# A change to a kernel

A Trainium2 kernel in raw Bass. Each change is traced through the code before it is run; then its result is given, and at the end why.

## The inputs

From the reference program:

~~~python
D_MODEL = 1024
BATCH = 1
SEQ = 512
DEPTH = 2
DEC_BATCH = 1
DEC_SEQ = 32
PAST_LEN = 512
CHUNK = 64
N_RET_HEADS = 4
RET_DK = 128
RET_DV = 256
RET_ROPE_THETA = 10000.0
N_DIFF_HEADS = 8
DIFF_HD = 64
DIFF_ROT = DIFF_HD // 4
ROPE_THETA = 500000.0
Q_BLOCK = 128
D_FF = 2816
CONV_W = 3
EPS = 1e-6
RET_QK = N_RET_HEADS * RET_DK
RET_V = N_RET_HEADS * RET_DV
DIFF_W = N_DIFF_HEADS * 2 * DIFF_HD
SPLITS = (RET_QK, RET_QK, RET_V, RET_V, DIFF_W, DIFF_W, DIFF_W, D_MODEL, D_MODEL)
IN_W = sum(SPLITS)
kernel_name = 'hybrid_retention_diffattn_streaming_step'
_drawn_inputs = setup_inputs
def setup_inputs(seed: int = 0) -> dict:
    key = jax.random.key(seed)
    ks = jax.random.split(key, 24)
    def nrm(k, shape, scale):
        return jax.random.normal(k, shape, jnp.float32) * scale
    return {
        'x_prompt': nrm(ks[0], (BATCH, SEQ, D_MODEL), 1.0),
        'x_sample': nrm(ks[1], (DEC_BATCH, DEC_SEQ, D_MODEL), 1.0),
        'cache_k': nrm(ks[2], (DEPTH, DEC_BATCH, PAST_LEN, N_DIFF_HEADS, 2 * DIFF_HD), 1.0),
        'cache_v': nrm(ks[3], (DEPTH, DEC_BATCH, PAST_LEN, N_DIFF_HEADS, 2 * DIFF_HD), 1.0),
        'state_ret': nrm(ks[4], (DEPTH, DEC_BATCH, N_RET_HEADS, RET_DK, RET_DV), 0.5),
        'state_conv': nrm(ks[5], (DEPTH, DEC_BATCH, CONV_W - 1, 2 * D_FF), 1.0),
        'norm1_g': 1.0 + nrm(ks[6], (DEPTH, D_MODEL), 0.05),
        'w_in': nrm(ks[7], (DEPTH, D_MODEL, IN_W), D_MODEL ** -0.5),
        'ret_norm_g': 1.0 + nrm(ks[8], (DEPTH, RET_DV), 0.05),
        'q_norm_g': 1.0 + nrm(ks[9], (DEPTH, DIFF_HD), 0.05),
        'k_norm_g': 1.0 + nrm(ks[10], (DEPTH, DIFF_HD), 0.05),
        'lambda_q1': nrm(ks[11], (DEPTH, DIFF_HD), 0.1),
        'lambda_k1': nrm(ks[12], (DEPTH, DIFF_HD), 0.1),
        'lambda_q2': nrm(ks[13], (DEPTH, DIFF_HD), 0.1),
        'lambda_k2': nrm(ks[14], (DEPTH, DIFF_HD), 0.1),
        'diff_norm_g': 1.0 + nrm(ks[15], (DEPTH, 2 * DIFF_HD), 0.05),
        'w_branch_a': nrm(ks[16], (DEPTH, RET_V, D_MODEL), RET_V ** -0.5),
        'w_branch_b': nrm(ks[17], (DEPTH, DIFF_W, D_MODEL), DIFF_W ** -0.5),
        'w_out': nrm(ks[18], (DEPTH, D_MODEL, D_MODEL), D_MODEL ** -0.5),
        'norm2_g': 1.0 + nrm(ks[19], (DEPTH, D_MODEL), 0.05),
        'w_up': nrm(ks[20], (DEPTH, D_MODEL, 2 * D_FF), D_MODEL ** -0.5),
        'conv_w': nrm(ks[21], (DEPTH, CONV_W, 2 * D_FF), CONV_W ** -0.5),
        'conv_b': nrm(ks[22], (DEPTH, 2 * D_FF), 0.02),
        'w_down': nrm(ks[23], (DEPTH, D_FF, D_MODEL), D_FF ** -0.5),
    }
def setup_inputs(seed=0):
    import zlib
    import numpy as np
    out = dict(_drawn_inputs(seed))
    spreads = {}
    factors = {'conv_b': 2.787}
    for name, (base, spread) in spreads.items():
        noise = np.random.default_rng([zlib.crc32(name.encode()), seed]).standard_normal(out[name].shape)
        drawn = base * np.exp(spread * noise) if base else spread * noise
        out[name] = __import__('jax').numpy.asarray(drawn.astype(out[name].dtype))
    for name, factor in factors.items():
        out[name] = (out[name] * factor).astype(out[name].dtype)
    return out
~~~

## The kernel

This version passes the check below. Parts that the changes do not touch are left out, as marked.

~~~python
from contextlib import ExitStack, contextmanager
import numpy as np
import concourse.bass as bass
from concourse import mybir
F32 = mybir.dt.float32
F32R = mybir.dt.float32r
ALU = mybir.AluOpType
ACT = mybir.ActivationFunctionType
AX = mybir.AxisListType.X
ds = bass.ds
P = 128
DEPTH = 2
D_MODEL = 1024
SEQ = 512
DEC = 32
PAST = 512
TOK = SEQ + DEC
# ... lines 18 to 20 left out
ROWS = [P] * NT + [DEC]
RET_HEADS, RET_DK, RET_DV = 4, 128, 256
DIFF_HEADS, DIFF_HD, DIFF_ROT = 8, 64, 16
# ... lines 24 to 62 left out
        np.eye(P, dtype=f), rc.reshape(P, -1), rs.reshape(P, -1), dc.reshape(P, -1), dsn.reshape(P, -1),
# ... lines 64 to 70 left out
        self.keys = {}
# ... lines 72 to 81 left out
class Stream:
# ... lines 83 to 109 left out
    def leave(self):
        if self.pending:
            self.settle()
# ... lines 113 to 116 left out
    def at(self, sem, key=None, k=None):
        if k is None:
            k = self.known.keys[(self.phase, sem, key)] if self.known else 1
        k = max(k, self.waited.get(sem, k))
        if sem in self.pending and k > self.waited[sem]:
            self.settle()
        self.waited[sem] = k
        self.pending.add(sem)
        if self.known is None:
            return self.handles(sem), 1
        c = self.known
        if self.phase == "P":
            return self.handles(sem), k
        value = c.per.get("P", {}).get(sem, 0) + k
        if self.phase == "end":
            return self.handles(sem), value + DEPTH * c.layer(sem)
        value += c.start(self.phase).get(sem, 0)
        if c.layer(sem):
            value = self.layer * c.layer(sem) + value
        each = c.per.get(self.phase, {}).get(sem, 0)
        if self.index is not None and each:
            value = self.index * each + value
        return self.handles(sem), value
    def own(self):
        sem, k = self.last or (self.step, self.here.get(self.step, 0))
        return self.at(sem, k=k)
    def up(self, sem, key=None, n=1):
        self.pending.clear()
        self.here[sem] = self.here.get(sem, 0) + n
        if key is not None:
            assert (self.phase, sem, key) not in self.seen.keys, (self.phase, sem, key)
            self.seen.keys[(self.phase, sem, key)] = self.here[sem]
        if n == 1:
            self.last = (sem, self.here[sem])
        return self.handles(sem), n
    def note(self, sem, key):
        self.seen.keys[(self.phase, sem, key)] = self.here[sem]
    def settle(self):
        self.e.sem_inc(self.handles("settled"), 1)
        self.pending.clear()
# ... lines 157 to 159 left out
def program(nc, A, known):
# ... lines 161 to 163 left out
    with ctx:
# ... lines 165 to 168 left out
        def sb(name, shape, dt=F32, stack=ctx):
            return stack.enter_context(nc.sbuf_tensor(name, shape, dt))
# ... lines 171 to 189 left out
        at = 0
# ... lines 191 to 203 left out
        par = sb("par", [P, DEPTH, NVEC + 12 * FT + 2 * DIFF_HD])
# ... lines 205 to 216 left out
        odif = sb("odif", [P, TILES, D_MODEL])
        sTs_x = sb("sTs", [DEC, DEC])
        qx = sb("qx", [P, DEC])
        mix = ExitStack()
        mer = sb("mer", [P, KC, TOK], F32, mix)
        base = ExitStack()
# ... lines 223 to 229 stand in the diff
            prob = sb("prob", [P, 2, 1024], F32, s)
            aT = sb("aT", [P, 2, SEQ], F32, s)
            rt = sb("rt", [P, 2, TILES * 4 * 8], F32, s)
            kc_n = sb("kc_n", [P, NT, HW], F32, s)
            vc_n = sb("vc_n", [P, NT, HW], F32, s)
            kcT = sb("kcT", [P, SEQ], F32, s)
# ... lines 236 to 240 left out
        with ExitStack() as s:
# ... lines 242 to 246 left out
            decay = sb("decay", [P, 2, SEQ], F32, s)
# ... lines 248 to 258 left out
            up = sb("up", [P, 2, 2, GP + 2], F32, s)
# ... lines 260 to 264 left out
        ps = ctx.enter_context(nc.psum_tensor("ps", [P, 4096], F32))
        BANK = dict(mm0=0, mm1=512, s0=1024, s0b=1536, s1=2048, s1b=2560, t=3072, o=3584)
# ... lines 267 to 271 left out
        def pv(bank, rows, n, off=0):
            return ps[0:rows, BANK[bank] + off:BANK[bank] + off + n]
# ... lines 274 to 294 left out
        def span(part):
            return slice(0, TOK) if part is None else slice(part * HALF, (part + 1) * HALF)
# ... lines 297 to 305 left out
        def sync_program(S):
# ... lines 307 to 318 left out
            e.dma_start(prob[:, :, 0:4 * DIFF_HD], A["lambdas"]).then_inc(*S.up("lambdas", "in", n=16))
            with S.layers() as l:
                for phase, _ in ORDER:
                    with S.body(phase) as i:
# ... lines 323 to 328 left out
                        if phase == "D":
                            for j, what in enumerate(us):
                                load_unit(phase, j, what)
                                if j == 1:
                                    e.wait_ge(*S.at("o_ready", k=0))
                                    e.wait_ge(*S.at("t_ready", k=0))
                                    e.wait_ge(*S.at("pool_step", k=0))
# ... lines 336 to 338 left out
                        elif phase == "R":
                            for j, what in enumerate(us):
# ... lines 341 to 349 left out
                                if j % 3 == 1 and j < 11:
                                    h = j // 3
                                    e.wait_ge(*(S.at("dve_free_s1", ("snew", h - 1)) if h else S.at("dve_free_s1", k=0)))
                                    if h % 2 == 0:
                                        e.dma_start(decay[:, :, :].rearrange("p h n -> p (h n)"),
                                                    A["tab_decay"][:, h * SEQ:(h + 2) * SEQ]).then_inc(*S.up("decay_in", ("d", h), n=16))
# ... lines 356 to 372 left out
        def pool_program(S):
# ... lines 374 to 383 left out
            def power(n, key, at=0):
                e.wait_ge(*S.at("dve_step", ("ms", key)))
                e.tensor_tensor(rstd[:, at:at + n], ms[:, at:at + n], mhalf[:, at:at + n], ALU.pow).then_inc(
                    *S.up("pool_step", ("rstd", key)))
# ... lines 388 to 391 left out
            S.prime("pool_step", 1)
            e.memset(mhalf[:, :], -0.5).then_inc(*S.up("pool_step"))
            e.memset(one[:, :], 1.0).then_inc(*S.up("pool_step", "one"))
            lo("P", 0)
            with S.layers() as l:
                with S.body("S"):
                    for s in ("mm_ready", "act_step", "dve_step", "cs_out"):
                        e.wait_ge(*S.at(s, k=0))
                    S.settle()
                    e.memset(rawq[:, NT, :], 0.0).then_inc(*S.up("pool_step", "zeroed"))
                    e.memset(rawk[:, NT, :], 0.0).then_inc(*S.up("pool_step"))
                    e.memset(odif[:, NT, :], 0.0).then_inc(*S.up("pool_step"))
# ... lines 404 to 413 stand in the diff
                    lo("D", 1)
                    power(20, "q")
                    lo("D", 2)
                    power(20, "k")
                    lo("D", 3)
                    lo("D", 4)
                with S.body("R"):
                    for j in range(1, UNITS["R"] + 1):
                        lo("R", j)
                        if j % 3 == 2:
                            h = j // 3
                            e.wait_ge(*S.at("dve_step", ("ms", "ret", h)))
                            e.tensor_tensor(rsr[:, :], msr[:, :], mhalf[:, 0:TILES], ALU.pow).then_inc(*S.up("pool_step", ("rstd", "ret", h)))
# ... lines 427 to 441 left out
        def pe_program(S):
# ... lines 443 to 459 left out
            def ready(ins, *keys):
                ins.then_inc(*S.up("mm_ready", keys[0]))
                for k in keys[1:]:
# ... lines 463 to 465 left out
            def t_tile(j, col, half, X, act=0, dve=0, bank=None, chunk=None, last=None):
# ... lines 467 to 479 left out
                keys = [("T", j, col, half)] + ([("end", j)] if (col and half if last is None else last) else [])
                ready(ins, *keys)
            def stats(bank):
# ... lines 483 to 487 left out
                blocks = [(m, m * P, (m + 1) * P) for m in range(NT)] + [(NT, SEQ - DEC, TOK), (NT, SEQ, TOK)]
# ... lines 489 to 491 left out
            def spread(bank, other):
# ... lines 493 to 495 left out
                for m in range(TILES):
                    r = ROWS[m]
                    ins = e.matmul(pv(bank, P, r, m * P), rs1[0:r, m:m + 1].broadcast_to([r, P]), ident[0:r, 0:r],
                                   start=True, stop=True)
                ins.then_inc(*S.up("s_ready", "spread"))
            def n_tile(j, m, X, XS, act=0, dve=0, chunk=None, bank=None):
# ... lines 502 to 514 left out
                else:
                    out = pv(bank, 2 * DEC, UC)
                    for c in range(KC):
                        st = XS[:, c, :, :].rearrange("p v s -> p (v s)")
                        e.matmul(out, st, whi[:, slot(S.phase, j), c * UC:(c + 1) * UC], start=(c == 0), stop=False)
                        ins = e.matmul(out, st, wlo[:, slot(S.phase, j), c * UC:(c + 1) * UC], start=False, stop=(c == KC - 1))
# ... lines 521 to 532 left out
            def feature_transposes(src, bank, key, act, dve):
                acquire(bank, act, dve)
                for m in range(TILES):
                    ins = e.transpose(pv(bank, P, ROWS[m], m * P), src(m), ident[0:ROWS[m], 0:ROWS[m]])
                ins.then_inc(*S.up("s_ready", key))
# ... lines 538 to 541 left out
            S.prime("s_ready", 1)
            e.wait_ge(*S.at("pool_step", "one"))
            with S.layers():
                with S.body("S"):
# ... lines 546 to 567 left out
                    for c in range(KC):
                        st = xs[:, c, :, :].rearrange("p v s -> p (v s)")
                        e.matmul(out, st, whi[:, 0, c * UC:(c + 1) * UC], start=(c == 0), stop=False)
                        ins = e.matmul(out, st, wlo[:, 0, c * UC:(c + 1) * UC], start=False, stop=(c == KC - 1))
                    ready(ins, ("N", 0, NT), ("end", 0))
                with S.body("D"):
# ... lines 574 to 577 left out
                        e.wait_ge(*S.at(f"cache_k{hh}", "in"))
                        acquire("t", act=1)
                        for c in range(NT):
                            ins = e.transpose(pv("t", P, P, c * P), kc_n[:, c, :], ident)
                        ins.then_inc(*S.up("t_ready", ("kc", hh)))
                    def queries(m):
                        if m == 1:
                            e.wait_ge(*S.at("tables", k=0))
                            e.wait_ge(*S.at("dve_step", ("rope", "q")))
                            for hh in range(2):
                                feature_transposes(lambda m: rawq[0:ROWS[m], m, hh * P:(hh + 1) * P], f"s{hh}", ("q", hh), 1, 2)
                    n_unit(1, hl1, xs, after=queries, last_bank="o")
                    cached_keys(0)
                    filled = [0, None]
                    def fill(n):
                        for kind, t, c in FILL[filled[0]:filled[0] + n]:
                            u = 2 if kind == "g" else 3
                            if (t, c) == (0, 0) and kind != "s":
                                e.wait_ge(*S.at("w_ready", k=u))
                            if c == 0:
                                filled[1] = mm_bank()
                                acquire(filled[1], act=1, dve=int(kind == "s"))
                            bank, s = filled[1], slot("D", u)
                            if kind == "g":
# ... lines 602 to 608 left out
                                keys = [("T", 2, t // 2, t % 2)] + ([("end", 2)] if t == 3 else [])
                            elif kind == "q":
# ... lines 611 to 616 left out
                                keys = [("N", 3, t)]
                            else:
                                out = pv(bank, 2 * DEC, UC)
                                st = xs[:, c, :, :].rearrange("p v s -> p (v s)")
                                e.matmul(out, st, whi[:, s, c * UC:(c + 1) * UC], start=(c == 0), stop=False)
                                ins = e.matmul(out, st, wlo[:, s, c * UC:(c + 1) * UC], start=False, stop=(c == KC - 1))
                                keys = [("N", 3, NT), ("end", 3)]
                            if c == KC - 1:
                                ready(ins, *keys)
                        filled[0] += n
                    fill(FILL_FIRST)
                    for hh in range(2):
                        if hh == 0:
                            e.wait_ge(*S.at("dve_step", ("rope", "k")))
                        feature_transposes(lambda m: rawk[0:ROWS[m], m, hh * P:(hh + 1) * P], f"s{hh}", ("k", hh), 1, 0)
                    steps = [(hh, ib) for hh in range(2) for ib in range(TILES)]
                    def scores(n):
                        hh, ib = steps[n]
                        bank = f"s{n % 2}"
                        if ib < NT:
                            acquire(bank, act=1)
                            if n == 0:
                                e.wait_ge(*S.at("act_free_s0", ("q", 0)))
                                e.wait_ge(*S.at("dve_free_s0", ("q1", 0)))
                                e.wait_ge(*S.at("act_free_s0", ("k", 0)))
                            if n == 5:
                                e.wait_ge(*S.at("dve_free_s1", ("q1", 1)))
# ... lines 644 to 656 stand in the diff
                    def weighted(n):
                        hh, ib = steps[n]
                        e.wait_ge(*S.at("dve_step", ("a", n)))
                        if ib < NT:
                            acquire("t", act=1)
                            for jb in range(ib + 1):
                                ins = e.transpose(pv("t", P, P, jb * P), prob[:, n % 2, jb * P:(jb + 1) * P], ident)
                            ins.then_inc(*S.up("t_ready", ("a", n)))
                        else:
                            acquire("t", act=2, dve=2)
                            S.settle()
                            for c in range(TILES):
                                ins = e.transpose(pv("t", ROWS[c], 2 * DEC, c * 2 * DEC),
                                                  prob[0:2 * DEC, n % 2, c * P:c * P + ROWS[c]], ident[0:2 * DEC, 0:2 * DEC])
                            ins.then_inc(*S.up("t_ready", ("a", n)))
                    def values(n):
# ... lines 673 to 682 left out
                        else:
# ... lines 684 to 686 left out
                            for c in range(TILES):
                                r = ROWS[c]
# ... lines 689 to 706 left out
                with S.body("R"):
                    start()
                    tile[0] = 0
                    for hh in range(RET_HEADS):
# ... lines 711 to 715 left out
                        for v in range(2):
                            feature_transposes(lambda m: rk[0:ROWS[m], m, v * P:(v + 1) * P], f"s{v}", ("qk", hh, v), 1, 0)
                        e.wait_ge(*S.at("w_ready", k=u + 2))
                        def rscores(jb):
                            n = SEQ - jb * P
                            if jb == 0:
                                e.wait_ge(*S.at("act_free_s0", ("qk", hh, 0)))
                                e.wait_ge(*S.at("act_free_s1", ("qk", hh, 1)))
# ... lines 724 to 727 left out
                            e.matmul(pv(bank, P, n, (jb % 2) * 512), krT[:, jb * P:(jb + 1) * P], qrT[:, jb * P:SEQ],
                                              start=True, stop=True).then_inc(*S.up("s_ready", ("ret", hh, jb)))
                        def outs(ib):
                            bank = "to"[ib % 2]
                            acquire(bank, act=1, dve=1)
                            e.wait_ge(*S.at(("dve_free_s0", "dve_free_s1")[ib // 2], ("sT", hh, ib)))
# ... lines 734 to 748 left out
                        S.settle()
                        e.matmul(pv("s0", DEC, DEC), krT[:, SEQ:TOK], qrT[:, SEQ:TOK], start=True, stop=True).then_inc(
                            *S.up("s_ready", ("rets", hh)))
# ... lines 752 to 756 left out
                        e.wait_ge(*S.at("dve_free_s0", ("sTs", hh)))
                        e.wait_ge(*S.at("sin_in", ("s", hh)))
                        S.settle()
# ... lines 760 to 768 left out
                        e.matmul(pv("s1", P, RET_DV), kz[0:DEC, NT, :], vr[0:DEC, NT, :], start=True, stop=True).then_inc(
                            *S.up("s_ready", ("snew", hh)))
                with S.body("M"):
# ... lines 772 to 779 left out
                    def ret_chunk(c):
                        if c == 0:
                            e.wait_ge(*S.at("act_step", k=0))
                        feature_transposes(lambda m: oret[0:ROWS[m], c, m, :], f"s{c % 2}", ("ret", c), 1, 1)
# ... lines 784 to 786 left out
                    def ret_ready(c, half):
                        if c == 0:
                            e.wait_ge(*S.at("dve_free_s1", ("lo", "ret", KC - 3)))
                        if c == KC - 2:
                            e.wait_ge(*S.at("dve_free_s0", ("lo", "ret", KC - 2)))
                        if c == KC - 1:
                            e.wait_ge(*S.at("dve_free_s1", ("lo", "ret", KC - 1)))
                    def dif_chunk(c):
                        if c in (0, 4):
                            e.wait_ge(*S.at("dve_step", ("odif", c // 4)))
                        feature_transposes(lambda m: odif[0:ROWS[m], m, c * P:(c + 1) * P], f"s{c % 2}", ("dif", c), 1, 1)
# ... lines 798 to 800 left out
                    def dif_ready(c, half):
                        if c == 0:
                            e.wait_ge(*S.at("dve_free_s1", ("lo", "dif", KC - 3)))
                        if c == KC - 2:
                            e.wait_ge(*S.at("dve_free_s0", ("lo", "dif", KC - 2)))
                        if c == KC - 1:
                            e.wait_ge(*S.at("dve_free_s1", ("lo", "dif", KC - 1)))
# ... lines 808 to 878 left out
        def act_program(S):
            e = S.e
            def hi(phase, j, part):
# ... lines 882 to 894 left out
                e.activation(whi[:, s, a:b], raw[:, s, a:b], ACT.Copy).then_inc(*S.up("hi_ready", ("hi", j, part)))
# ... lines 896 to 898 left out
            def rest_copy(bank, key, prev, scaled=True):
# ... lines 900 to 902 left out
                src = ps[DEC:2 * DEC, BANK[bank]:BANK[bank] + UC]
                e.activation(rest[:, :], src, ACT.Copy, scale=rs1[DEC:2 * DEC, NT:TILES] if scaled else 1.0).then_inc(
                    *S.up(f"act_free_{bank}", ("rest",) + key))
            def norm_hi(c, part, g):
                h = span(part)
                S.settle()
                e.activation(hl1[:, c, 0, h], x[:, c, h], ACT.Copy, scale=g).then_inc(*S.up("h_hi", ("hi", c, part)))
# ... lines 910 to 920 left out
            def sample_copies():
                e.wait_ge(*S.at("h_lo", ("lo", KC - 1, 1)))
                e.wait_ge(*S.at("h_hi", ("hi", KC - 1, 1)))
                e.activation(xs[:, :, :, :].rearrange("p c v s -> p (c v) s"),
                             hl1[:, :, :, SEQ:TOK].rearrange("p c v s -> p (c v) s"), ACT.Copy).then_inc(*S.up("xs_ready"))
            for b in BANK:
# ... lines 927 to 937 left out
            e.wait_ge(*S.at("pool_step", "one"))
# ... lines 939 to 949 left out
            with S.layers() as l:
                with S.body("S"):
# ... lines 952 to 957 left out
                    for m in range(NT):
                        e.wait_ge(*S.at("mm_ready", ("N", 0, m)))
                        e.activation(rawq[:, m, :], pv(S_BANKS[m], P, UC), ACT.Copy, scale=rs1[:, m:m + 1]).then_inc(
                            *S.up(f"act_free_{S_BANKS[m]}", ("q", m)))
                    rest_copy(S_BANKS[NT], ("N", 0, NT), None)
                with S.body("D") as p:
# ... lines 964 to 968 left out
                    for s in ("dve_step", "dve_free_o", "kv_out", "o_ready", "t_ready", "dve_free_mm0", "dve_free_s1b",
                              "act_free_mm0", "act_free_mm1", "act_free_t", "act_free_o", "act_free_s0", "act_free_s1"):
                        e.wait_ge(*S.at(s, k=0))
                    prev = None
                    for u, (name, buf) in enumerate((("k", rawk), ("v", vd))):
                        for m in range(TILES):
# ... lines 975 to 978 left out
                            if m < NT:
                                e.wait_ge(*S.at("mm_ready", ("N", u, m)))
                                e.activation(buf[:, m, :], pv(bank, P, UC), ACT.Copy, scale=rs1[:, m:m + 1]).then_inc(
# ... lines 982 to 985 left out
                            if u == 0 and m == 0:
                                square(rawq, "q")
                            if u == 1 and m == 0:
                                e.wait_ge(*S.at("dve_free_o", ("rest", "k")))
                                e.wait_ge(*S.at("dve_step", ("ss", "q")))
                                square(rawk, "k")
                            if u == 1 and m == 2:
# ... lines 993 to 999 stand in the diff
                    e.wait_ge(*S.at("t_ready", ("kc", 0)))
                    e.activation(kcT[:, :], pv("t", P, PAST), ACT.Copy).then_inc(*S.up("act_free_t", ("kc", 0)))
                    cache_load(S, e, l, p, 1, "k")
                    def take_filled(n):
                        for kind, tt in filled_at(n):
                            if kind == "g":
# ... lines 1006 to 1008 left out
                                S.settle()
                                e.activation(mer[:, ds(p * 2 + tt // 2, 1), (tt % 2) * HALF:(tt % 2 + 1) * HALF].rearrange("p a b -> p (a b)"),
                                             pv(bank, P, HALF), ACT.Copy).then_inc(*S.up(f"act_free_{bank}", ("ga", tt)))
# ... lines 1012 to 1014 left out
                            elif kind == "q":
                                bank = f"mm{tt % 2}"
                                e.wait_ge(*S.at("mm_ready", ("N", 3, tt)))
                                if tt == 0:
                                    e.wait_ge(*S.at("s_ready", ("q", 1)))
                                e.activation(rawq[:, tt, :], pv(bank, P, UC), ACT.Copy, scale=rs1[:, tt:tt + 1]).then_inc(
# ... lines 1021 to 1045 left out
                    def turn(n):
# ... lines 1047 to 1051 left out
                        if ib < NT:
                            e.activation(aT[:, n % 2, 0:(ib + 1) * P], pv("t", P, (ib + 1) * P), ACT.Copy).then_inc(
                                *S.up("act_free_t", ("aT", n)))
                        else:
                            v = pv("t", P, TILES * 2 * DEC).rearrange("p (c n) -> p c n", c=TILES)
                            e.activation(aTt[:, 0:NT, :], v[:, 0:NT, DEC:2 * DEC], ACT.Copy).then_inc(*S.up("act_free_t"))
                            e.activation(aTt[0:DEC, NT, :], v[0:DEC, NT, DEC:2 * DEC], ACT.Copy).then_inc(
                                *S.up("act_free_t", ("aTt", n)))
                    def out(n):
                        hh, ib = steps[n]
                        r = ROWS[ib]
                        e.wait_ge(*S.at("o_ready", (hh, ib)))
                        e.wait_ge(*S.own())
                        S.settle()
                        dst = odif[0:r, ib, ds(p * 2 * HW + hh * HW, HW)]
                        e.activation(dst, pv("o", r, HW), ACT.Copy, scale=rinv[0:r, n % 4, 0:1] if ib < NT else 1.0).then_inc(
                            *S.up("act_free_o", key=("o", n)))
                    take_filled(-1)
                    for hh in range(2):
                        e.wait_ge(*S.at("s_ready", ("k", hh)))
                        e.activation(kdT[:, hh, :], pv(f"s{hh}", P, TOK), ACT.Copy).then_inc(
# ... lines 1073 to 1080 left out
                    for n in range(10):
                        if n == 6:
                            e.wait_ge(*S.at("t_ready", ("kc", 1)))
                            e.wait_ge(*S.own())
                            e.activation(kcT[:, :], pv("t", P, PAST), ACT.Copy).then_inc(*S.up("act_free_t", ("kc", 1)))
# ... lines 1086 to 1096 left out
                with S.body("R"):
                    prev = None
                    t = 0
                    for s in ("dve_step", "s_ready", "o_ready", "t_ready", "dve_free_t", "dve_free_o", "dve_free_s0", "dve_free_s1", "dve_free_mm0",
                              "dve_free_mm1", "kv_out"):
                        e.wait_ge(*S.at(s, k=0))
                    def scale_ret(hh, m):
                        r = ROWS[m]
                        v = oret[0:r, 2 * hh:2 * hh + 2, m, :]
                        e.wait_ge(*S.at("dve_step", ("rsr", hh)))
                        e.activation(v, v, ACT.Copy, scale=rsr[0:r, m:m + 1]).then_inc(
                            *S.up("act_step", key=("oret", hh) if m == NT else None))
                    for hh in range(RET_HEADS):
                        for u, buf in ((0, rk), (1, vr), (2, gs)):
                            if hh == 0 and u == 0:
                                continue
                            for m in range(TILES):
# ... lines 1114 to 1116 left out
                                if m == 0 and hh and u == 0:
                                    e.wait_ge(*S.at("dve_step", ("kz", hh - 1)))
                                    e.wait_ge(*S.at("s_ready", ("qk", hh - 1, 1)))
                                if m == 0 and hh and u == 1:
                                    e.wait_ge(*S.at("s_ready", ("snew", hh - 1)))
# ... lines 1122 to 1128 left out
                                if m < NT:
# ... lines 1130 to 1134 left out
                                    else:
                                        e.activation(buf[:, m, :], pv(bank, P, UC), ACT.Copy, scale=rs1[:, m:m + 1]).then_inc(
# ... lines 1137 to 1152 left out
                            if u == 1:
                                for v, dst in ((0, qrT), (1, krT)):
                                    e.wait_ge(*S.at("s_ready", ("qk", hh, v)))
                                    e.wait_ge(*S.own())
                                    e.activation(dst[:, :], pv(f"s{v}", P, TOK), ACT.Copy).then_inc(
# ... lines 1158 to 1160 left out
                        if hh:
                            e.wait_ge(*S.at("st_out0", ("st", hh - 1)))
# ... lines 1163 to 1165 left out
                        e.activation(sout[:, 0, :], pv("o", P, RET_DV), ACT.Copy).then_inc(*S.up("act_free_o", ("sfin", hh)))
                        for b, (name, w, key) in enumerate((("state_ret_prompt", "act_free_o", ("sfin", hh)),
                                                            ("state_ret_sample", "dve_free_s1", ("snew", hh)))):
                            e.wait_ge(*S.at(w, key))
                            e.dma_start(A[name][ds(l, 1), 0, hh:hh + 1].rearrange("a h d e -> d (a h e)"),
                                        sout[:, b, :]).then_inc(*S.up(f"st_out{b}", ("st", hh), n=16))
                    for m in range(TILES):
                        scale_ret(RET_HEADS - 1, m)
                with S.body("M"):
                    for j in range(16):
                        kind = j // 4
                        if kind == 0:
                            for tt in range(4):
# ... lines 1179 to 1184 left out
                                if j >= 2:
                                    c = 4 * (j - 2) + tt
                                    g = column(l, RET_G + c % 2)
                                    e.wait_ge(*S.at("s_ready", ("ret", c)))
# ... lines 1189 to 1191 left out
                                    e.activation(hl2[:, c, 0, :], pv(f"s{c % 2}", P, TOK), ACT.Copy, scale=g).then_inc(
# ... lines 1193 to 1207 left out
                        elif kind == 1:
# ... lines 1209 to 1211 left out
                            for c in (2 * u, 2 * u + 1):
                                e.wait_ge(*S.at("s_ready", ("dif", c)))
# ... lines 1214 to 1217 left out
                                e.activation(hl1[:, c, 0, :], pv(f"s{c % 2}", P, TOK), ACT.Copy, scale=gd[:, ds(l, 1)]).then_inc(
                                    *S.up(f"act_free_s{c % 2}", ("dif", c)))
                        elif kind == 2:
                            u = j - 8
                            for tt in range(4):
# ... lines 1223 to 1230 left out
                                e.activation(hl2[:, c, 0, h0:h0 + HALF], mer[:, c, h0:h0 + HALF], ACT.Copy, scale=0.5).then_inc(
# ... lines 1232 to 1245 left out
                def feed_forward(phase):
# ... lines 1247 to 1263 left out
                    def gated_hi(j):
                        e.wait_ge(*S.at("dve_step", ("af", j)))
                        e.wait_ge(*S.own())
                        e.activation(act[:, j, 0, :], af[:, :], ACT.Copy).then_inc(*S.up("act_step", key=("ahi", j)))
                    def last_rows(j):
                        for q in range(2):
                            c0 = SEQ if q == 0 else TOK + 2
                            e.wait_ge(*S.own())
                            e.activation(cs[:, 2 * q:2 * q + 2, :].rearrange("p t (s c) -> p s t c", s=2)[:, :, :, j],
                                         up[:, j % 2, :, c0:c0 + 2], ACT.Copy).then_inc(*S.up("act_step", key=("cs", j) if q else None))
                    def state_rows(j):
                        if j >= 2:
                            e.wait_ge(*S.at("dve_step", ("taps", j - 2, 0)))
                        for s in range(2):
                            k = f * FB + j + s * FT
                            e.wait_ge(*S.own())
                            e.activation(up[:, j % 2, s, SEQ + 2:SEQ + 4],
                                         conv[:, ds(l, 1), 0:2, k:k + 1].rearrange("p a v c -> p (a v c)"), ACT.Copy).then_inc(
# ... lines 1282 to 1331 left out
        def squares(S, e, hh, ib):
            r = ROWS[ib]
# ... lines 1334 to 1339 left out
        def dve_program(S):
# ... lines 1341 to 1352 left out
            def spread_copy(bank, scale):
                e.wait_ge(*S.at("s_ready", "spread"))
# ... lines 1355 to 1378 left out
            for b in BANK:
# ... lines 1380 to 1388 left out
            for l in range(DEPTH):
                v = prob[:, l, 0:4 * DIFF_HD].rearrange("p (a b) -> p a b", a=4)
                e.wait_ge(*S.own())
                e.tensor_tensor(v[:, 0:2, :], v[:, 0:2, :], v[:, 2:4, :], ALU.mult).then_inc(*S.up("dve_step"))
# ... lines 1393 to 1403 left out
                e.tensor_tensor(lam[:, l:l + 1], lam[:, l:l + 1], lamc[:, l:l + 1], ALU.subtract).then_inc(*S.up("dve_step"))
# ... lines 1405 to 1407 left out
                e.tensor_copy(sgn[DEC:2 * DEC, l:l + 1], lam[0:DEC, l:l + 1]).then_inc(*S.up("dve_step"))
            for l in range(DEPTH):
                e.wait_ge(*S.own())
                e.tensor_tensor(gd[:, l:l + 1], vecs[:, l, 18:19], lamc[:, 2 + l:3 + l], ALU.mult).then_inc(*S.up("dve_step"))
            with S.layers() as l:
# ... lines 1413 to 1417 left out
                with S.body("S"):
# ... lines 1419 to 1423 left out
                    e.tensor_scalar(hr[:, :], rs1[:, :], 0.5, None, ALU.mult).then_inc(*S.up("dve_step"))
                    e.wait_ge(*S.at("pool_step", "zeroed"))
                    sample_sum(rawq[0:DEC, NT, :], S_BANKS[NT], ("N", 0, NT), "q")
                with S.body("D") as p:
                    lreg = l
                    e.wait_ge(*S.at("pool_step", k=0))
                    def qk_sums(name):
                        e.wait_ge(*S.at("act_step", ("sq", name)))
                        e.wait_ge(*S.own())
                        e.tensor_reduce(ss[:, 0:20], prob[:, :, :].rearrange("p a b -> p (a b)")[:, 0:TILES * UC].rearrange(
                            "p (g d) -> p g d", d=DIFF_HD), AX, ALU.add).then_inc(*S.up("dve_step", key=("ss", name)))
                        mean(20, DIFF_HD, name)
                    def qk_apply(buf, name, v, between=None):
                        e.wait_ge(*S.at("pool_step", ("rstd", name)))
                        b3 = buf[:, :, :].rearrange("p m (h d) -> p (m h) d", d=DIFF_HD)
                        e.wait_ge(*S.own())
                        e.tensor_tensor(b3, b3, rstd[:, 0:20].unsqueeze(2).broadcast_to([P, 20, DIFF_HD]), ALU.mult).then_inc(
                            *S.up("dve_step"))
                        e.wait_ge(*S.own())
                        e.tensor_tensor(b3, b3, qkg[:, ds(lreg, 1), v, :].broadcast_to([P, 20, DIFF_HD]), ALU.mult).then_inc(
# ... lines 1444 to 1446 left out
                        b4 = buf[:, :, :].rearrange("p m (h d) -> p m h d", d=DIFF_HD)
# ... lines 1448 to 1451 left out
                        e.tensor_tensor(t1, x2, s, ALU.mult).then_inc(*S.up("dve_step"))
                        e.wait_ge(*S.own())
                        e.tensor_tensor(t2, x1, s, ALU.mult).then_inc(*S.up("dve_step"))
                        e.wait_ge(*S.own())
                        e.tensor_tensor(x1, x1, c, ALU.mult).then_inc(*S.up("dve_step"))
                        e.wait_ge(*S.own())
                        e.tensor_tensor(x2, x2, c, ALU.mult).then_inc(*S.up("dve_step"))
                        e.wait_ge(*S.own())
                        e.tensor_tensor(x1, x1, t1, ALU.subtract).then_inc(*S.up("dve_step"))
                        e.wait_ge(*S.own())
                        e.tensor_tensor(x2, x2, t2, ALU.add).then_inc(*S.up("dve_step", key=("rope", name)))
                    qk_sums("q")
                    qk_apply(rawq, "q", 0, lambda: sample_sum(rawk[0:DEC, NT, :], "o", ("N", 0, 4), "k"))
                    qk_sums("k")
# ... lines 1466 to 1476 stand in the diff
                    def maxes(n):
                        hh, ib = steps[n]
                        b = n % 2
                        e.wait_ge(*S.at("s_ready", ("s", n)))
                        if n >= 2:
                            e.wait_ge(*S.at("act_free_s%d" % b, ("exp", n - 2)))
                        if ib < NT:
                            k = (ib + 1) * P
# ... lines 1485 to 1541 left out
                    e.wait_ge(*S.at("s_ready", ("q", 1)))
                    sample_sum(rawq[0:DEC, NT, :], "mm0", ("N", 3, 4), "q'")
                with S.body("R"):
                    for hh in range(RET_HEADS):
                        head = hh
                        t0 = 15 * hh - 5
                        if hh == 0:
                            for s in ("s_ready", "o_ready", "t_ready", "kv_out", "act_step", "act_free_t", "act_free_mm0", "act_free_mm1", "dve_free_mm0"):
# ... lines 1550 to 1560 left out
                        if hh:
                            e.wait_ge(*S.at("s_ready", ("snew", hh - 1)))
                        e.wait_ge(*S.own())
                        e.tensor_tensor(t1, x2, s, ALU.mult).then_inc(*S.up("dve_step"))
                        e.wait_ge(*S.own())
                        e.tensor_tensor(t2, x1, s, ALU.mult).then_inc(*S.up("dve_step"))
                        e.wait_ge(*S.own())
                        e.tensor_tensor(x1, x1, c, ALU.mult).then_inc(*S.up("dve_step"))
                        e.wait_ge(*S.own())
                        e.tensor_tensor(x2, x2, c, ALU.mult).then_inc(*S.up("dve_step"))
                        e.wait_ge(*S.own())
                        e.tensor_tensor(x1, x1, t1, ALU.subtract).then_inc(*S.up("dve_step"))
                        e.wait_ge(*S.own())
                        e.tensor_tensor(x2, x2, t2, ALU.add).then_inc(*S.up("dve_step", key=("rope", hh)))
# ... lines 1575 to 1580 left out
                        e.tensor_tensor(qx[:, :], qrT[:, SEQ:TOK], xi[:, head, :], ALU.mult).then_inc(
# ... lines 1582 to 1589 left out
                        def decayed(jb):
                            n = SEQ - jb * P
                            bank = ("s0", "s1")[jb // 2]
                            e.wait_ge(*S.at("s_ready", ("ret", hh, jb)))
# ... lines 1594 to 1598 left out
                        def gated(ib):
                            bank = "to"[ib % 2]
                            r = ROWS[ib]
# ... lines 1602 to 1616 left out
                        e.wait_ge(*S.at("s_ready", ("rets", hh)))
                        e.wait_ge(*S.own())
                        e.tensor_tensor(sTs_x[:, :], pv("s0", DEC, DEC), decay[0:DEC, hh % 2, 0:DEC], ALU.mult).then_inc(
                            *S.up("dve_free_s0", ("sTs", hh)))
# ... lines 1621 to 1634 left out
                        e.wait_ge(*S.at("s_ready", ("snew", hh)))
                        e.wait_ge(*S.at("sin_in", ("s", hh)))
                        e.wait_ge(*(S.at("st_out1", ("st", hh - 1)) if hh else S.at("st_out1", k=0)))
# ... lines 1638 to 1645 left out
                        e.wait_ge(*S.at("pool_step", ("rstd", "ret", hh)))
                        e.tensor_tensor(rsr[:, :], rsr[:, :], rs1[:, :], ALU.mult).then_inc(*S.up("dve_step", key=("rsr", hh)))
                with S.body("M"):
# ... lines 1649 to 1656 left out
                    def scale_dif(q, m0, m1):
                        if m0 == 0:
                            e.wait_ge(*S.at("pool_step", ("rstd", f"dif{q}")))
# ... lines 1660 to 1754 left out
                def feed_forward(phase):
# ... lines 1756 to 1759 left out
                    def evict(j, s, half):
# ... lines 1761 to 1766 left out
                        else:
                            e.tensor_tensor(up[:, j % 2, s, 2 + HALF:2 + SEQ], pv(bank, P, SEQ - HALF), spread_rstd[:, HALF:SEQ], ALU.mult).then_inc(
                                *S.up(f"dve_free_{bank}"))
                            e.tensor_tensor(up[:, j % 2, s, 4 + SEQ:4 + TOK], pv(bank, P, DEC, SEQ - HALF), spread_rstd[:, SEQ:TOK], ALU.mult).then_inc(
# ... lines 1771 to 1820 left out
                    for n in range(2 * KC):
# ... lines 1822 to 1827 left out
                        else:
                            v = x[:, c, HALF:SEQ]
                            e.tensor_tensor(v, v, pv(bank, P, SEQ - HALF), ALU.add).then_inc(*S.up(f"dve_free_{bank}"))
                            v = x[:, c, SEQ:TOK]
                            e.tensor_tensor(v, v, pv(bank, P, DEC, SEQ + 2 - HALF), ALU.add).then_inc(*S.up(f"dve_free_{bank}", ("x", n)))
# ... lines 1833 to 1868 left out
def lay_out(inputs):
# ... lines 1870 to 1896 left out
    rows = np.concatenate([inputs["x_prompt"][0], inputs["x_sample"][0]], axis=0)
# ... lines 1898 to 1926 left out
~~~

## The check

Each version is built for the chip and then run in the instruction-level simulator with its race detector on. The run must end, and the outputs must be finite and agree with the reference within bounds. A version can fail by a data race, a semaphore race, a deadlock, NaN or inf, wrong values, a read of memory that it has not written, or a refusal by the build. The simulator fills memory that was never written with NaN and refuses most reads of bytes that still belong to an earlier tile.

## Change 1, to the kernel above

~~~diff
--- before.py
+++ after.py
@@ -223,7 +223,8 @@
         rawq = sb("rawq", [P, TILES, UC], F32, base)
         rk = rawq
         with ExitStack() as s:
-            qz = sb("qz", [P, 2, 2 * TOK], F32, s)
+            qdT = sb("qdT", [P, 2, TOK], F32, s)
+            qs = sb("qs", [P, 2, 2 * DEC], F32, s)
             kdT = sb("kdT", [P, 2, TOK], F32, s)
             vd = sb("vd", [P, TILES, UC], F32, s)
             rawk = sb("rawk", [P, TILES, UC], F32, s)
@@ -404,10 +405,7 @@
                     e.memset(nmax[:, :, :], 0.0).then_inc(*S.up("pool_step"))
                     e.wait_ge(*S.own())
                     S.settle()
-                    e.memset(qz[DIFF_HD:P, :, 0:TOK], 0.0).then_inc(*S.up("pool_step"))
-                    e.wait_ge(*S.own())
-                    S.settle()
-                    e.memset(qz[0:DIFF_HD, :, TOK:2 * TOK], 0.0).then_inc(*S.up("pool_step"))
+                    e.memset(qs[:, :, :], 0.0).then_inc(*S.up("pool_step"))
                     lo("S", 1)
                     norm_power("t")
                 with S.body("D") as p:
@@ -644,13 +642,13 @@
                                 e.wait_ge(*S.at("act_free_s1", ("k", 1)))
                             keys = (ib + 1) * P
                             for c in range(2):
-                                o = c * (TOK + DEC) + ib * P
-                                ins = e.matmul(pv(bank, P, keys, c * 512), qz[:, hh, o:o + P], kdT[:, hh, 0:keys],
+                                rows = slice(c * DIFF_HD, (c + 1) * DIFF_HD)
+                                ins = e.matmul(pv(bank, P, keys, c * 512), qdT[rows, hh, ib * P:(ib + 1) * P], kdT[rows, hh, 0:keys],
                                                start=True, stop=True)
                         else:
                             acquire(bank, act=1)
                             e.wait_ge(*S.at("act_free_t", ("kc", hh)))
-                            st = qz[:, hh, SEQ:SEQ + 2 * DEC]
+                            st = qs[:, hh, :]
                             e.matmul(pv(bank, 2 * DEC, PAST), st, kcT[:, :], start=True, stop=True)
                             ins = e.matmul(pv(bank, 2 * DEC, DEC, PAST), st, kdT[:, hh, SEQ:TOK], start=True, stop=True)
                         ins.then_inc(*S.up("s_ready", ("s", n)))
@@ -993,7 +991,7 @@
                                 e.wait_ge(*S.at("pool_step", k=0))
                                 for hh in range(2):
                                     e.wait_ge(*S.at("s_ready", ("q", hh)))
-                                    e.activation(qz[0:DIFF_HD, hh, 0:TOK], pv(f"s{hh}", DIFF_HD, TOK), ACT.Copy,
+                                    e.activation(qdT[:, hh, :], pv(f"s{hh}", P, TOK), ACT.Copy,
                                                  scale=DIFF_HD ** -0.5).then_inc(*S.up(f"act_free_s{hh}", ("q", hh)))
                     hi("D", 3, 0)
                     hi("D", 3, 1)
@@ -1466,11 +1464,11 @@
                     for hh in range(2):
                         e.wait_ge(*S.at("s_ready", ("q", hh)))
                         e.wait_ge(*S.own())
-                        e.tensor_scalar(qz[DIFF_HD:P, hh, TOK + DEC:TOK + DEC + SEQ], ps[DIFF_HD:P, BANK[f"s{hh}"]:BANK[f"s{hh}"] + SEQ], DIFF_HD ** -0.5, None, ALU.mult).then_inc(
-                            *S.up(f"dve_free_s{hh}", key=("q0", hh)))
-                        e.wait_ge(*S.own())
-                        e.tensor_scalar(qz[DIFF_HD:P, hh, TOK:TOK + DEC], ps[DIFF_HD:P, BANK[f"s{hh}"] + SEQ:BANK[f"s{hh}"] + TOK], DIFF_HD ** -0.5, None, ALU.mult).then_inc(
-                            *S.up(f"dve_free_s{hh}", key=("q1", hh)))
+                        for c in range(2):
+                            rows = slice(c * DIFF_HD, (c + 1) * DIFF_HD)
+                            o = BANK[f"s{hh}"] + SEQ
+                            e.tensor_scalar(qs[rows, hh, c * DEC:(c + 1) * DEC], ps[rows, o:o + DEC], DIFF_HD ** -0.5, None, ALU.mult).then_inc(
+                                *S.up(f"dve_free_s{hh}", key=(f"q{c}", hh)))
                     qk_apply(rawk, "k", 1)
                     sample_sum(vd[0:DEC, NT, :], "o", ("N", 1, 4), "v")
                     steps = [(hh, ib) for hh in range(2) for ib in range(TILES)]
~~~

### Trace

1. Diff inventory.
   - Hunk 1: `qz` [P, 2, 1088] is replaced by `qdT` [P, 2, 544] and `qs` [P, 2, 64] in the same stack. Per partition, 8704 bytes become 4352 + 512 = 4864, so later members of that stack move down 3840 bytes.
   - Hunk 2 (Pool, phase S): two half-partition memsets and the `own`/`settle` between them become one memset of all of `qs`.
   - Hunk 3 (PE, `scores`): prompt blocks contract 64 rows of `qdT` and `kdT`; the sample block uses `qs[:, hh, :]`.
   - Hunk 4 (ACT): the query copy reads `pv(f"s{hh}", P, TOK)`, all 128 partitions, into `qdT`. It formerly read 64 partitions.
   - Hunk 5 (DVE): the upper-half prompt copy goes. Two copies of the 32 sample columns are made, from partitions 0:64 and 64:128, into `qs`.

2. Space and placement. The stack shrinks, so there is no overflow. Does the move expose stale tenants? `qs` is cleared in S after `for s in ("mm_ready", "act_step", "dve_step", "cs_out")` waits with k=0. The first writer of `qdT` is ACT in D, after `e.wait_ge(*S.at("pool_step", k=0))`, and therefore behind that Pool work. Some DMA lines that write shifted buffers are left out, so those aliases cannot be checked fully; the printed guards name phases, not addresses.

3. Memset against the DVE writes of `qs`. DVE opens D with `e.wait_ge(*S.at("pool_step", k=0))`, which counts all of S's Pool increments. The clear therefore lands before the diagonal blocks. Dropping one memset drops one `pool_step` increment; no printed key belonged to it, and `S.here` recounts the rest.

4. Contents of `qs`. For c=0, rows 0:64 go to columns 0:32. For c=1, rows 64:128 go to columns 32:64. The other two blocks are the memset zeros. The old slice `qz[:, hh, 512:576]` held the lower rows in 512:544 and the upper rows in 544:576, zeros elsewhere. The operand is the same [128, 64] matrix, and the output is still `2 * DEC` = 64 rows. Nothing is read unwritten.

5. Prompt scores by hand.
   - n=0: hh=0, ib=0, keys=128. c=0 contracts rows 0:64 of query columns 0:128 with `kdT` columns 0:128 into column 1024. c=1 contracts rows 64:128 into 1536.
   - n=3: ib=3, keys=512, query columns 384:512, bank `s1`; outputs 2048:2560 and 2560:3072.
   - n=8: hh=1, ib=3, bank `s0`, the same shapes.
   - The old operand had zeros in the other half, so each sum is unchanged. Start partitions 0 and 64 match in both operands.

6. Do the two row tiles collide in PSUM? The Trainium skill's PSUM page forbids different row tiles from writing one bank at once. Here 1024 is bank 2 and 1536 is bank 3; for `s1`, banks 4 and 5. The banks differ, and each matmul starts and stops its own group. The increment sits on the c=1 matmul, and the TensorE page says matmuls complete in program order, so it covers c=0.

7. PE waits for the new operands. At n=0 PE waits on `act_free_s0` key `("q", 0)`, `dve_free_s0` key `("q1", 0)` and `("k", 0)`. Key `("q1", 0)` is the second increment in hunk 5, so both `qs` blocks for hh=0 are in. At n=5 PE waits on `("q1", 1)` and `("k", 1)`. The ACT copy of k for hh=1 stands behind the ACT copy of q on a FIFO queue, so `qdT[:, 1]` is written. Operands are covered.

8. Reuse of `s0`/`s1` by the key transposes. `feature_transposes(..., 1, 0)` registers no DVE release for its own use, and hh=0 first waits on `("rope", "k")`. That increment comes from `qk_apply(rawk, "k", 1)`, placed after both hunk 5 loops on DVE. DVE reads are finished by then for both banks.

9. The two DVE copies in the inner loop have no `own` wait between them. They read different partitions, write disjoint blocks of `qs`, and each has a single PSUM input with an SBUF output. No byte that one of them writes is read or written by the other, so no hazard arises between them.

10. ACT against DVE in PSUM. `TOK` is 544, so ACT's `pv("s0", P, TOK)` reads columns 1024:1568, that is bank 2 whole and the first 32 columns of bank 3, now on partitions 0:128. DVE reads `o = 1024 + 512 = 1536`, columns 1536:1568: bank 3, partitions 0:64, then 64:128. Formerly ACT had partitions 0:64 and DVE `DIFF_HD:P`, so their quadrants were disjoint. Now all four quadrants of bank 3 are read by both. For hh=1 it is bank 5 (2560:2592).

11. Does anything order those reads? ACT waits on `pool_step` k=0 and `s_ready` `("q", hh)`; DVE waits on `s_ready` `("q", hh)` and its own last increment. DVE has no wait on `act_free_s0` `("q", 0)`, and ACT's block has none on `dve_free_s0`. Earlier links come too early: DVE's `qk_sums("k")` waits on `("sq", "k")`, which ACT issues at u=1, m=0, before the m=2 block holding these copies. After that square, ACT has the m=1 and m=2 evictions and the query copies while DVE has a 1280-element reduce, `mean`, and these copies. No edge separates the two, and the spans are close enough to overlap.

12. Is a read beside a read harmless? The Trainium skill's PSUM page says it is not: ScalarE and VectorE on one bank and quadrant at once raise `PSUM_COLLISION`, reads against reads included, and colliding readers mostly get wrong data. The remaining doubt is whether the simulator's detector reports a read pair; no printed line settles that.

13. Weighing. Arithmetic, zeros, operand waits and row-tile banks hold. The one open fault is the unordered ACT and DVE access to banks 3 and 5, created by hunk 4 widening to `P` while hunk 5 takes in rows 0:64 and keeps rows 64:128. It is met in the first layer's D phase, ahead of any score. The forecast is a PSUM bank conflict; a pass remains possible if paired reads go unreported.

Verdict before the run: it fails with a data race (chance of passing: 40 in 100).

### Result

The version failed with a data race.

~~~text
PsumBankConflict: PSUM bank conflict (core 0): Activation READ(ps) and the earlier DVE READ(ps) both use PSUM bank 3, partitions 0-31, and nothing orders them: the earlier instruction is DVE instruction #51 and engine Activation is only synchronized with DVE instructions through #48.
Prior Instruction I-15852 : DVE TensorScalarPtr wait:S[dve_step]>=R[DVE_tmp_15849] out=[dt.float32@qs_set:[[128, 64], [1, 32]]] in=[dt.float32@ps_set+1536:[[4096, 64], [1, 32]], 0.125] op0=AluOpType.mult reverse0=False op1=AluOpType.bypass reverse1=False apply_transpose=False is_tensor_scalar_addr=False is_scalar_tensor_tensor=False is_tensor_tensor_scan=False negate_second_output=False  update:S[dve_free_s0]++1
Current Instruction I-11189 : ACT Activation wait:S[s_ready]>=R[Activation_tmp_11186] out=[dt.float32@qdT_set:[[1088, 128], [1, 544]]] in=[dt.float32@ps_set+1024:[[4096, 128], [1, 544]], 0, 0.125, 0] func=ActivationFunctionType.Copy  update:S[act_free_s0]++1
~~~

## Trying a fix

Steps 10 to 12 found this fault. DVE #51 is the c=0 copy (`ps` 1536, 64 partitions, 32 columns); ACT's read starts at 1024. A repair that keeps these reads must order both pairs, `s0` and `s1`; DVE can wait on the existing key `("q", hh)`.

~~~diff
--- before.py
+++ after.py
@@ -1465,4 +1465,5 @@
                         e.wait_ge(*S.at("s_ready", ("q", hh)))
                         e.wait_ge(*S.own())
+                        e.wait_ge(*S.at(f"act_free_s{hh}", ("q", hh)))
                         for c in range(2):
                             rows = slice(c * DIFF_HD, (c + 1) * DIFF_HD)
~~~

Each pair of DVE copies now follows ACT's read of the same banks. The printed ACT waits before that read need only earlier DVE work, so no cycle shows. ACT's next `act_free_s0` or `act_free_s1` increment follows `("rope", "k")`, hence this wait, so the count is safe. The remaining risk is the 3840-byte shift: left-out buffers may now alias D tensors under guards that no longer cover them. A pass is likelier than not. Chance of passing: 77 in 100.

The patched version passed the check.

The run passed, so in the simulator the added wait closes both pairs, `s0` and `s1`, without a deadlock and without a fault from the 3840-byte shift; the patched version was not run on a chip. It cures the fault and keeps all five hunks. It gives up the overlap that the first kernel allowed between ACT's and DVE's reads of the query banks. The printed lines show no further place to mend.

## Why change 1 failed

The rule comes from the message and from the Trainium skill's PSUM page: two engines may not touch one bank and quadrant at once, reads against reads included. In the first kernel ACT read partitions 0:64 and DVE read `DIFF_HD:P`, so their quadrants were disjoint and no wait between them was needed. The pair that the message names, in partitions 0-31, comes from hunk 5's new read of rows 0:64, which ACT read already; hunk 4 adds the clash with the c=1 copy in rows 64:128. A chip would be harmed whenever both engines read one quadrant of bank 3 or of bank 5 at once: an error, and mostly wrong data.

The trace in hindsight. The forecast was right. Steps 10 and 11 decided it and hold. The result settles the doubt left in steps 12 and 13, whether the detector reports a read pair: it does. The same overlap in bank 5 for hh=1 follows from the code but is not named by the message; the patched version orders it too, and no run tested it alone. Step 2 rested partly on left-out DMA lines, as it said; the pass shows no fault from the move. The trace named no second fault, and none showed.

To carry over. When an engine's PSUM access is added or widened, list every other engine's access to each bank and 32-partition quadrant it now covers, reads included, and find the wait that orders each pair.
